# A change to a kernel

A Trainium2 kernel in raw Bass. Each change is traced through the code before it is run; then its result is given, and at the end why.

## The inputs

From the reference program:

~~~python
D_MODEL = 1024
BATCH = 1
SEQ = 512
DEPTH = 1
RET_HEADS = 4
RET_DK = 64
RET_DV = 128
RET_CHUNK = 128
DSA_HEADS = 8
DSA_KV_HEADS = 2
DSA_HD = 64
IDX_HEADS = 8
IDX_HD = 64
TOPK_MAX = 256
Q_BLOCK = 128
N_EXPERTS = 32
TOP_K = 4
D_EXPERT = D_MODEL
SWIGLU_LIMIT = 7.0
SWIGLU_ALPHA = 1.702
MOE_BLOCK = 128
EPS = 1e-6
RET_W = RET_HEADS * RET_DV
DSA_W = DSA_HEADS * DSA_HD
MIX_W = RET_W + DSA_W
IN_SPLITS = (RET_HEADS * RET_DK,
             RET_HEADS * RET_DK,
             RET_W,
             RET_W,
             DSA_HEADS * DSA_HD,
             DSA_KV_HEADS * DSA_HD,
             DSA_KV_HEADS * DSA_HD,
             IDX_HEADS * IDX_HD,
             IDX_HD,
             IDX_HEADS)
IN_COLS = sum(IN_SPLITS)
kernel_name = 'hybrid_retention_dsa_moe_layer'
_drawn_inputs = setup_inputs
def setup_inputs(seed: int = 0) -> dict:
    key = jax.random.key(seed)
    ks = jax.random.split(key, 16)
    f32 = jnp.float32
    def nrm(k, shape, scale):
        return jax.random.normal(k, shape, f32) * scale
    return {
        'x': nrm(ks[0], (BATCH, SEQ, D_MODEL), 1.0),
        'c': nrm(ks[1], (BATCH, D_MODEL), 1.0),
        'ada_w': nrm(ks[2], (DEPTH, D_MODEL, 6 * D_MODEL), 0.5 * D_MODEL ** -0.5),
        'ada_b': nrm(ks[3], (DEPTH, 6 * D_MODEL), 0.02),
        'norm1_g': 1.0 + nrm(ks[4], (DEPTH, D_MODEL), 0.02),
        'w_in': nrm(ks[5], (DEPTH, D_MODEL, IN_COLS), D_MODEL ** -0.5),
        'mix_scale': 1.0 + nrm(ks[6], (DEPTH, MIX_W), 0.02),
        'w_o': nrm(ks[7], (DEPTH, MIX_W, D_MODEL), MIX_W ** -0.5),
        'norm2_g': 1.0 + nrm(ks[8], (DEPTH, D_MODEL), 0.02),
        'router_w': nrm(ks[9], (DEPTH, D_MODEL, N_EXPERTS), D_MODEL ** -0.5),
        'router_b': nrm(ks[10], (DEPTH, N_EXPERTS), 0.01),
        'w_gu': nrm(ks[11], (DEPTH, N_EXPERTS, D_MODEL, 2 * D_EXPERT), D_MODEL ** -0.5),
        'b_gu': nrm(ks[12], (DEPTH, N_EXPERTS, 2 * D_EXPERT), 0.01),
        'w_down': nrm(ks[13], (DEPTH, N_EXPERTS, D_EXPERT, D_MODEL), D_EXPERT ** -0.5),
        'b_down': nrm(ks[14], (DEPTH, N_EXPERTS, D_MODEL), 0.01),
        'final_g': 1.0 + nrm(ks[15], (D_MODEL,), 0.02),
    }
def setup_inputs(seed=0):
    import zlib
    import numpy as np
    out = dict(_drawn_inputs(seed))
    spreads = {}
    factors = {'norm1_g': 3.105,
     'mix_scale': 6.937,
     'norm2_g': 11.527,
     'router_b': 21.462,
     'b_gu': 43.538,
     'b_down': 180.167,
     'final_g': 22.802}
    for name, (base, spread) in spreads.items():
        noise = np.random.default_rng([zlib.crc32(name.encode()), seed]).standard_normal(out[name].shape)
        drawn = base * np.exp(spread * noise) if base else spread * noise
        out[name] = __import__('jax').numpy.asarray(drawn.astype(out[name].dtype))
    for name, factor in factors.items():
        out[name] = (out[name] * factor).astype(out[name].dtype)
    return out
~~~

## The kernel

This version passes the check below. Parts that the changes do not touch are left out, as marked.

~~~python
import math
from contextlib import ExitStack
import numpy as np
import concourse.bass as bass
from concourse import mybir
ALU = mybir.AluOpType
ACT = mybir.ActivationFunctionType
AX = mybir.AxisListType
F32 = mybir.dt.float32
F32R = mybir.dt.float32r
BF16 = mybir.dt.bfloat16
I32 = mybir.dt.int32
U32 = mybir.dt.uint32
P = 128
D = 1024
S = 512
T = S // P
# ... lines 18 to 22 left out
N_SEL = min(256, S // 4)
E = 32
K = 4
# ... lines 26 to 28 left out
CAP = P
BLOCKS = S // CAP
OVER = (S * K) // (CAP + 1)
# ... lines 32 to 37 left out
SLOT = 2048
SLOTS = 6
SEQUENCE = "A" * 8 + "WWWBBBWBWBBW" + "BWBBW" * 2 + "BBWBWB" + "OOOO"
LOAD_A, LOAD_W, LOAD_B, LOAD_O = [[n for n, m in enumerate(SEQUENCE) if m == which] for which in "AWBO"]
assert [n % SLOTS for n in LOAD_O] == [0, 1, 2, 3]
GU, DN = 8, 4
CHUNKS = GU + DN
PARTS = 4
HALF = SLOT // 2
AHEAD = 4
A_VEC = 0
A_HT = A_VEC + 1
A_IK = A_HT + KD
A_IQ = A_IK + 1
A_IT = A_IQ + 4
A_AK = A_IT + 1
A_AV = A_AK + 1
A_AQ = A_AV + 1
A_VT = A_AQ + 1
A_RQ = A_VT + 4
A_RK = A_RQ + 2
A_M0 = A_RK + 2
A_RV = A_M0 + 1
A_M1 = A_RV + 2 * T
A_MIX = A_M1 + 1
A_H2 = A_MIX
D_RG = 0
D_RS = D_RG + T
D_WO = D_RS + T * RH
AFTER_MIX = ["o00", "o01", "o10", "o11", "o20", "l0", "o21", "l1", "c0", "o30", "l2", "c1", "o31", "c2", "l3", "c3"]
SMALL = [name for name in AFTER_MIX if name[0] != "o"]
D_ = {name: D_WO + n for n, name in enumerate(AFTER_MIX)}
W_HALVES = 24
KEY_COLS = HD + IH
def parts_through(h):
    return max(h, 1)
PAIRS = [(q, 4 + (q ^ 1)) for q in range(4)]
STEPS = 4 * T
SUM_BANKS = [2, 4, 6, 0]
# ... lines 77 to 88 stand in the diff
def chunk_wide(n):
    i, c = divmod(n + DN, CHUNKS)
    if n < GU:
        return wide(0)
    return wide(i) if i < E and c < GU else wide(i - 1)
MAIN_CHUNKS = CHUNKS * E
SPLIT_CHUNKS = [n for n in range(MAIN_CHUNKS) if chunk_wide(n)]
RAW_CHUNKS = MAIN_CHUNKS - len(SPLIT_CHUNKS)
def splits_before(n):
    if isinstance(n, int) and n < MAIN_CHUNKS:
        return sum(m < n for m in SPLIT_CHUNKS)
    return n - RAW_CHUNKS
def wides_before(i):
    return ORDER[:i].count("H") if isinstance(i, int) and i <= E else i - N_NARROW
def narrows_before(i):
    return ORDER[:i].count("L")
SPLIT_EVERY = 3
H_DVE = 5
def build(nc, x, c, ada_w, ada_b, norm1_g, w_in, mix_scale, w_o, norm2_g, router_w, router_b,
          w_gu, b_gu, w_down, b_down, final_g, out):
    x = x.rearrange("b s d -> (b s) d")
    out = out.rearrange("b s d -> (b s) d")
    ada_w, w_in, w_o, router_w = ada_w[0], w_in[0], w_o[0], router_w[0]
    w_gu, b_gu, w_down, b_down = w_gu[0], b_gu[0], w_down[0], b_down[0]
    xn2_dram = nc.dram_tensor("xn2_rows", (S, D), F32, kind="Internal").ap()
    g_dram = nc.dram_tensor("g_rows", (2, D), F32, kind="Internal").ap()
    sum_dram = nc.dram_tensor("sum_rows", (S, D), F32, kind="Internal").ap()
    bias_g_dram = nc.dram_tensor("bias_g_parts", (4, E, 3, 512), BF16, kind="Internal").ap()
    b_rows_dram = nc.dram_tensor("b_rows_parts", (4, E, 256), F32, kind="Internal").ap()
    gate_dram = nc.dram_tensor("gate_rows", (S * K, 1), F32, kind="Internal").ap()
    ctx = ExitStack()
    with ctx:
        def sb(name, shape, dt=F32):
            return ctx.enter_context(nc.sbuf_tensor(name, shape, dt))
        def sem(name):
            return ctx.enter_context(nc.semaphore(name))
        banks = ctx.enter_context(nc.psum_tensor("bank", [P, 4096], F32))
        bank = [banks[:, 512 * i:512 * i + 512] for i in range(8)]
        ring = sb("ring", [P, SLOTS * SLOT])
# ... lines 128 to 131 left out
        def view(at, *dims):
            n = int(np.prod(dims))
            assert at + n <= AREA, (at, dims)
# ... lines 135 to 140 left out
        iqT = view(0, 4, S)
        rqT, rkT = view(0, 2, S), view(1024, 2, S)
        ikT = view(2048, S)
        akT = view(2560, S)
        aqT = view(3072, 4, S)
        rv = view(5120, T, 512)
        rgs = view(7168, T, 512)
        mrow, g_vals = view(12320, 2, S), view(13344, S)
        av = view(9216, T, 128)
        iw = view(9728, T, IH)
        iwT = view(16672, S)[HD:KEY_COLS, :]
        avT = view(7168, S)
        xn = view(3072, T, D)
        h_whole = [view(0 if k < 4 else 7168, 4, S)[:, k % 4, :] for k in range(KD)]
        RS_W = [S - P * m for m in range(T)]
        RS_AT = [sum(RS_W[:m]) for m in range(T)]
        rs = view(9760, 2, sum(RS_W))
        pr = view(9760, 4, 2, S)
        NEG_AT = [0, 128, 384, 768]
        neg = view(13856, 1280)
        rel = view(15136, 3, S)
# ... lines 162 to 164 left out
        decay = view(15136, RH, S)
        rsig = view(9760, T, S)
# ... lines 167 to 172 left out
        isq = view(11264, 2 * K, P)
        isl = view(12288, 2 * K, P)
        first_slots = view(7680, T, P)
        first_rank = view(8192, T)
        zeros = view(8256, S // 2).bitcast(BF16)
# ... lines 178 to 195 left out
        ident = sb("ident", [P, P])
        ones = sb("ones", [P, P])
        dist = sb("dist", [P, S])
        future = sb("future", [P, S])
        iota_p = dist[:, 0:P]
        after = dist[:, P:2 * P]
        vec_in = view(0, P)[0:72, :]
        eid = sb("eid", [P, 1])
        tok4 = sb("tok4", [P, T * K])
# ... lines 205 to 224 left out
        idxf = sb("idxf", [P, T * K])
        dgate = sb("dgate", [P, T, K])
        gates = sb("gates", [P, T, K])
        rank = sb("rank", [P, T * K])
        blk = sb("blk", [P, T * K])
# ... lines 230 to 239 left out
        e_hi = sb("e_hi", [P, PARTS, SLOT], F32R)
        tail_at = area_at + (nc.sbuf_base - area_at) % 512
        e_lo_at = [nc.sbuf_base, nc.sbuf_base + 4 * SLOT, tail_at, tail_at + 4 * SLOT]
        e_lo = [nc.alloc_sbuf_tensor_at(f"e_lo{n}", [P, SLOT], F32R, offset=at) for n, at in enumerate(e_lo_at)]
        act_hi = nc.alloc_sbuf_tensor_at("act_hi", [P, KD, P], F32R, offset=tail_at + 4 * 5632)
        act_lo = nc.alloc_sbuf_tensor_at("act_lo", [P, KD, P], F32R, offset=tail_at + 4 * 6656)
        with ExitStack() as first:
            h_lo = first.enter_context(nc.sbuf_tensor("h_lo", [P, KD, S], F32R))
            h_hi = first.enter_context(nc.sbuf_tensor("h_hi", [P, KD, S], F32R))
            beyond_h = -(-nc.sbuf_base // 32) * 32
        ring_more = sb("ring_more", [P, 2 * SLOT])
        b_raw = ring_more[:, 0:512]
        b_part = ring_more[:, 768:768 + 3 * 256].bitcast(BF16).rearrange("p (j n) -> p j n", j=3)
        with ExitStack() as second:
            hT = second.enter_context(nc.sbuf_tensor("hT", [P, KD, S], F32))
            ro = hT[:, 0:4, :].rearrange("p t (h e) -> p t h e", h=RH)
        last_actT = nc.alloc_sbuf_tensor_at("last_actT", [P, 4, P], F32, offset=-(-nc.sbuf_base // 32) * 32)
        x_hi = sb("x_hi", [P, KD, P], F32R)
        x_lo = sb("x_lo", [P, KD, P], F32R)
        routes = sb("routes", [P, 1736])
        expert_at = sb("expert_at", [1, E], I32)
        tie, load_rank, keep_rows = [nc.alloc_sbuf_tensor_at(name, [P, E], F32, offset=beyond_h + 4 * E * n)[:]
                                     for n, name in enumerate(("tie", "load_rank", "keep_rows"))]
        gate_t = routes[:, 0:128]
        b_rows = ring[:, 4 * SLOT:4 * SLOT + D]
        last_token_of = routes[:, 768:773]
        hot = routes[:, 0:512].rearrange("p (n e) -> p n e", e=E)
        gate_of = routes[:, 640:768].rearrange("p (t e) -> p t e", e=E)
        gate_rows = routes[:, 640:768]
        hotC = routes[:, 512:640].rearrange("p (n e) -> p n e", e=E)
        hot32 = routes[:, 1024:1152].rearrange("p (t e) -> p t e", e=E)
        gate, gate_last = future[:, 65:66], future[:, 67:68]
        aidx = future[:, 66:67].bitcast(U32)
        tabT = routes[:, 1280:1408]
        tab = routes[:, 1408:1536]
        dstf, empty = routes[:, 1536:1584], routes[:, 1584:1632]
        dst_i, tok_i = routes[:, 1632:1680].bitcast(I32), routes[:, 1680:1736].bitcast(I32)
        consts_ready, late_consts = sem("consts_ready"), sem("late_consts")
        small_in, key_doubled, query_in = sem("small_in"), sem("key_doubled"), [sem("query_in0"), sem("query_in1")]
# ... lines 279 to 284 stand in the diff
        ada_used = sem("ada_used")
        silu_ready, rest_used, mrow_ready = sem("silu_ready"), sem("rest_used"), sem("mrow_ready")
        g_ready = sem("g_ready")
        w_hi_ready, w_lo_ready, rg_half = sem("w_hi_ready"), sem("w_lo_ready"), sem("rg_half")
        wo_used = sem("wo_used")
        act_full, act_taken = sem("act_full"), sem("act_taken")
        dve_full, dve_taken = sem("dve_full"), sem("dve_taken")
        dve_step, act_step, pool_step = sem("dve_step"), sem("act_step"), sem("pool_step")
        csig_ready = sem("csig_ready")
        rms_root, rms_inv = sem("rms_root"), sem("rms_inv")
        xn_ready = sem("xn_ready")
        h_copied, h_hi_ready, h_lo_ready = sem("h_copied"), sem("h_hi_ready"), sem("h_lo_ready")
        mod_full = sem("mod_full")
        key_copied = sem("key_copied")
        affine_ready = sem("affine_ready")
        score_full, score_taken = sem("score_full"), sem("score_taken")
        scores_read = sem("scores_read")
        rel_added, rgsig_ready = sem("rel_added"), sem("rgsig_ready")
        decay_raw, decay_ready = sem("decay_raw"), sem("decay_ready")
        g_bias_in, g_stored = sem("g_bias_in"), sem("g_stored")
        g1_in = sem("g1_in")
        ro_full, ro_taken, ro_summed, ret_ready = (sem("ro_full"), sem("ro_taken"), sem("ro_summed"),
                                                   sem("ret_ready"))
        ret_turned, ret_taken = sem("ret_turned"), sem("ret_taken")
        scales_ready = sem("scales_ready")
        logits_full, logits_taken, prob_ready = sem("logits_full"), sem("logits_taken"), sem("prob_ready")
        inv_ready, norm_ready, turned_full = sem("inv_ready"), sem("norm_ready"), sem("turned_full")
        turned_even, turned_odd = sem("turned_even"), sem("turned_odd")
        values_full, values_taken = sem("values_full"), sem("values_taken")
        x2_ready, xn2_ready, xn2_stored = sem("x2_ready"), sem("xn2_ready"), sem("xn2_stored")
        router_in = sem("router_in")
        hot_ready = sem("hot_ready")
        places_ready, places_used = sem("places_ready"), sem("places_used")
        table_in, table_full = sem("table_in"), sem("table_full")
# ... lines 319 to 341 left out
        def slot(n):
            s = n % SLOTS
            return ring[:, s * SLOT:(s + 1) * SLOT]
# ... lines 345 to 347 left out
            if h == 0:
                return wcols(LOAD_W[0], KEY_COLS)
            return wcols(LOAD_W[h // 2])[:, :, (h % 2) * P:(h % 2 + 1) * P]
        def split_half(parts, h):
            width = KEY_COLS if h == 0 else P
            return parts[:, h % AHEAD, 0:KD * width].rearrange("p (k n) -> p k n", k=KD)
        def raw(s):
            return ring[:, s * SLOT:(s + 1) * SLOT]
        QUERY = [A_AQ] + [A_VT + 1 + m for m in range(3)]
        HALF_PRODUCT = [A_IK, A_IK] + [A_IQ + m for m in range(4)] + [A_AK, A_AV] + QUERY
        HALF_PRODUCT += [A_RQ, A_RQ + 1, A_RK, A_RK + 1]
        def half_done(h):
            if h < len(HALF_PRODUCT):
                return act_full, HALF_PRODUCT[h] + 1
            if h < 18:
                return rg_half, 1
            if h < 20:
                return dve_full, D_RG + T
            return act_full, A_RV + T * ((h - 20) // 2 + 1)
        def abank(j):
            return bank[-j % 3]
        def hbank(k):
            return bank[1 + k % 7]
        def dbank(j):
            if j >= D_WO:
                name = AFTER_MIX[j - D_WO]
                return bank[6 + int(name[2])] if name[0] == "o" else bank[5 if SMALL.index(name) % 2 else 3]
            return bank[3] if j == D_RG + T - 1 else bank[4 + j % 3]
        class Opening:
            def __init__(self, i):
                self.i, self.n0 = i, CHUNKS * i
            def at(self, c):
                return self.n0 + c
            def raw_slot(self, c):
# ... lines 382 to 388 stand in the diff
            def at(self, c):
                return self.i * CHUNKS + (c - DN)
            def raw_slot(self, c):
# ... lines 392 to 398 stand in the diff
        def half_cols(n):
            return slice((n % 2) * 512, (n % 2) * 512 + 512)
        def bias_of(i):
            return bias_pair[i % 2 if isinstance(i, int) and i < E else 0]
        def bias_landed(i):
            if isinstance(i, int) and i < E:
                return g_rows_in[i % 2], 64 * (i // 2 + 1)
            return g_rows_in[0], i * 64 - 64 * (E // 2 - 1)
        block = ctx.enter_context(nc.Block())
        @block.sync
        def _(sp):
            sp.dma_start(cs[:], c.rearrange("o (p k) -> p (o k)", p=P)).then_inc(small_in, 16)
            sp.dma_start(vec_in[0:48, :], ada_b.rearrange("o (j p) -> (o j) p", p=P)).then_inc(small_in, 16)
            sp.dma_start(vec_in[48:56, :], norm1_g.rearrange("o (j p) -> (o j) p", p=P)).then_inc(small_in, 16)
            sp.dma_start(vec_in[56:64, :], norm2_g.rearrange("o (j p) -> (o j) p", p=P)).then_inc(small_in, 16)
            sp.dma_start(vec_in[64:72, :], mix_scale.rearrange("o (j p) -> (o j) p", p=P)).then_inc(small_in, 16)
            for t in range(T):
                sp.dma_start(xs[:, t, :], x[t * P:(t + 1) * P, :]).then_inc(x_in[t], 16)
            def load(n, dst, src):
                sp.dma_start(dst, src).then_inc(landed[n % SLOTS], 16)
            ada = ada_w.rearrange("(p k) n -> p k n", k=KD)
            win = w_in.rearrange("(k p) n -> p k n", p=P)
            wo = w_o.rearrange("(k p) n -> p k n", p=P)
            WIN_COLS = [None, 2304, 2560, 2048, None, None, 0, 256, 1024, 1280, 512, 768]
            def slot_free(n):
                which = SEQUENCE[n]
                if which == "A":
                    sp.wait_ge(ada_used, LOAD_A.index(n) + 1)
                elif which == "B":
                    sp.wait_ge(rest_used, LOAD_B.index(n) + 1)
                elif which == "W":
                    sp.wait_ge(w_lo_ready, parts_through(2 * LOAD_W.index(n) + 1))
            def w_in_load(i, n):
                if i == 0:
                    load(n, wcols(n, KEY_COLS), win[:, :, 2816:2888])
                elif i in (4, 5):
                    d = wcols(n)
                    for a in range(2):
                        for b in range(2):
                            at = 1536 + PAIRS[2 * (i - 4) + a][b] * HD
                            q = sp.dma_start(d[:, :, (2 * a + b) * HD:(2 * a + b + 1) * HD],
                                             win[:, :, at:at + HD])
                            if (a, b) == (1, 1):
                                q.then_inc(landed[n % SLOTS], 16)
                            else:
                                q.then_inc(query_in[i - 4], 16)
                else:
                    at = WIN_COLS[i]
                    load(n, wcols(n), win[:, :, at:at + 256])
            for n, which in enumerate(SEQUENCE):
                if n >= SLOTS:
                    slot_free(n - SLOTS)
                if which == "A":
                    k = LOAD_A.index(n)
                    load(n, slot(n), ada[:, k, 0:2048])
                elif which == "W":
                    w_in_load(LOAD_W.index(n), n)
                elif which == "B":
                    half, k = divmod(LOAD_B.index(n), KD)
                    load(n, slot(n), ada[:, k, 2048 * (half + 1):2048 * (half + 2)])
                else:
                    i = LOAD_O.index(n)
                    load(n, slot(n).rearrange("p (k n) -> p k n", k=2), wo[:, 2 * i:2 * i + 2, :])
# ... lines 462 to 471 stand in the diff
                    sp.wait_ge(chunk_used, before + 1)
                else:
                    sp.wait_ge(lo_ready, splits_before(before) + 1)
            def up_bias(i, e):
                if not isinstance(i, int) or i >= E:
                    sp.wait_ge(bias_used, i)
                elif i > 1:
                    sp.wait_ge(bias_used, i - 1)
                bias_g = bias_of(i)
                for g in range(4):
                    sp.dma_start(bias_g[32 * g:32 * g + 3, :],
                                 bias_g_dram[g, e, :, :]).then_inc(bias_landed(i)[0], 16)
            def opening(i, e):
                period = Opening(i)
                for c in range(GU):
                    if c == 6:
                        if i == 0:
                            sp.wait_ge(bias_stored, 16)
                        up_bias(i, e)
                        if i == 0:
                            up_bias(1, 1)
                    if i > 0 or c >= SLOTS:
                        raw_free(period, c)
                    elif c == 0:
                        sp.wait_ge(rest_used, 2 * KD)
                    elif 2 <= c < 5:
                        sp.wait_ge(wo_used, c - 1)
                    elif c == 5:
                        sp.wait_ge(dve_full, D_["o31"] + 1)
                    gu_chunk(period, c, e)
            def gate_up_chunks(i, e):
                period = Later(i)
                for c in range(GU):
                    raw_free(period, c)
                    gu_chunk(period, c, e)
                    if c == 4 and not isinstance(i, int):
# ... lines 508 to 521 stand in the diff
                sp.dma_start(b_raw[rows, 0:512], b_gu[:, 512 * g:512 * g + 512]).then_inc(bias_in, 16)
            opening(0, 0)
            e_before, e = 0, 1
            for i in range(1, E):
                gate_up_chunks(i, e)
                if i == 1:
                    sp.wait_ge(tables_ready, 1)
                if i + 1 < E:
                    e_next = sp.value_load(expert_at[0:1, i + 1:i + 2], min_val=0, max_val=E - 1)
                    up_bias(i + 1, e_next)
                down_chunks(i, e_before)
                e_before, e = e, e_next
            closing(E, e_before)
            raw_free(Later(E), DN)
            sp.wait_ge(b_rows_stored, 16)
            n_over = sp.value_load(over_i[0:1, 16:17], min_val=0, max_val=OVER)
            with sp.If(n_over > 0):
                e_first = sp.value_load(over_i[0:1, 0:1], min_val=0, max_val=E - 1)
                opening(E, e_first)
                with sp.Fori(E + 1, ITEMS) as i:
                    e = sp.value_load(over_i[0:1, bass.ds(i - E, 1)], min_val=0, max_val=E - 1)
                    e_before = sp.value_load(over_i[0:1, bass.ds(i - (E + 1), 1)], min_val=0, max_val=E - 1)
                    gate_up_chunks(i, e)
                    down_chunks(i, e_before)
                e_last = sp.value_load(over_i[0:1, OVER - 1:OVER], min_val=0, max_val=E - 1)
                closing(ITEMS, e_last)
                sp.wait_ge(lo_ready, splits_before(Later(ITEMS).at(0)))
            for t in range(T):
                sp.dma_start(b_rows[32 * t:32 * t + 32, :].rearrange("e (g n) -> e g n", g=4),
                             b_rows_dram.rearrange("g e n -> e g n")).then_inc(b_rows_in, 16)
            sp.wait_ge(all_scattered, 1)
            for t in range(T):
                sp.dma_start(xs[:, t, :], sum_dram[t * P:(t + 1) * P, :]).then_inc(y_in[t], 16)
            for n in range(2 * T):
                t, cols = n // 2, half_cols(n)
# ... lines 557 to 560 left out
        def _(pool):
# ... lines 562 to 569 left out
            done(nc.gpsimd.affine_select(out=ident[:], in_=ones[:], compare_op=ALU.is_equal, fill=0.0, base=0,
# ... lines 571 to 573 left out
            done(nc.gpsimd.iota(dist[:], pattern=[[1, S]], base=-384, channel_multiplier=-1,
                                allow_small_or_imprecise_dtypes=True))
            done(nc.gpsimd.iota(tok4[:], pattern=[[P * K, T], [1, K]], base=1, channel_multiplier=K,
# ... lines 577 to 581 left out
            for m, pair in enumerate(PAIRS):
                for b, h in enumerate(pair):
# ... lines 584 to 601 left out
            nc.gpsimd.iota(decay[:, RH - 1, :], pattern=[[1, S]], base=0, channel_multiplier=-1,
# ... lines 603 to 647 left out
            last_token, last_row = pool.to_reg(S - 1), pool.to_reg(S * K - 1)
# ... lines 649 to 673 left out
            def load_gates(before, into):
                pool.tensor_copy(sidx[:].bitcast(I32), dst_i[:, before]).then_inc(sidx_ready, 1)
# ... lines 676 to 680 left out
            def add_rows(i, before, rows, early=False):
# ... lines 682 to 685 left out
                pool.tensor_copy(aidx.bitcast(I32), tok_i[:, before]).then_inc(aidx_ready, 1)
# ... lines 687 to 694 left out
            def store(i, before):
                load_gates(before, gate)
                add_rows(i, before, ys)
            def opening(i):
# ... lines 699 to 701 left out
            def steady(i):
# ... lines 703 to 706 left out
                after, before = pool.snap(i + 2), pool.snap(i - 1)
                bring(i, bass.ds(after, 1))
                store(i, bass.ds(before, 1))
# ... lines 710 to 712 left out
            opening(0)
            pool.wait_ge(gates_ready, 1)
            pool.dma_start(gate_dram.rearrange("(t p k) o -> p t (k o)", t=T, k=K), gates[:]).then_inc(gates_stored, 16)
# ... lines 716 to 726 left out
            with pool.If(n_over > 0):
# ... lines 728 to 730 left out
                opening(E)
# ... lines 732 to 736 left out
        def _(a):
# ... lines 738 to 742 left out
            def copy(dst, src, scale=1.0):
                return nc.scalar.activation(dst, src, ACT.Copy, scale=scale)
            def affine(dst, src, scale, bias):
                return nc.scalar.activation(dst, src, ACT.Identity, scale=scale, bias=bias)
# ... lines 747 to 752 left out
            copy(nmax[:, 0, 0:1], ident[:, 0:1]).then_inc(y_ready, 1)
# ... lines 754 to 760 left out
            def w_hi_part(h):
                n = LOAD_W[h // 2]
                if h % 2 == 0:
                    a.wait_ge(landed[n % SLOTS], 16 * (n // SLOTS + 1))
# ... lines 765 to 784 left out
            def take(j, dst, scale=1.0, src=None):
                a.wait_ge(act_full, j + 1)
                copy(dst, abank(j)[:] if src is None else src, scale).then_inc(act_taken, 1)
# ... lines 788 to 822 left out
            def turned_rows(half):
                j = (A_M0, A_M1)[half]
                src = abank(j).rearrange("p (j g r) -> p g j r", j=4, r=32)[:, 2 - 2 * half:4 - 2 * half, :, 0]
                take(j, modB[:, 8 * half:8 * half + 8].rearrange("p (g j) -> p g j", g=2), 1.0, src)
# ... lines 827 to 895 left out
            def hi(period, c):
                n = period.at(c)
                a.wait_ge(*period.landed(c))
                if not isinstance(n, int) or n >= MAIN_CHUNKS:
# ... lines 900 to 902 left out
                copy(e_hi[:, c % PARTS, :], raw(period.raw_slot(c))).then_inc(hi_ready, 1)
# ... lines 904 to 913 left out
            def x_parts(i):
                for half in range(2):
# ... lines 916 to 921 left out
                    if isinstance(i, int) and not wide(i):
# ... lines 923 to 925 left out
            def act_parts(i):
                for half in range(2):
                    a.wait_ge(at_full, i * 2 + (half - 1))
                    if isinstance(i, int) and not wide(i - 1):
# ... lines 930 to 934 left out
            def glu(i, full):
                a.wait_ge(chunk_used, full)
                w = 512 if isinstance(i, int) and not wide(i) else 1024
# ... lines 938 to 942 left out
            def first_opening():
                period, after = Opening(0), Later(1)
                for c in range(PARTS, GU):
# ... lines 946 to 956 left out
                a.wait_ge(chunk_used, period.at(GU))
                copy(x_hi[:, 0:4, :], xgT[:, 0:4, :]).then_inc(xhi_ready, 1)
                glu(0, period.at(GU))
# ... lines 960 to 962 left out
            def opening(i):
                period, after = Opening(i), Later(i + 1)
                for c in range(PARTS, GU):
                    hi(period, c)
                glu(i, period.at(GU))
# ... lines 968 to 970 left out
            def steady(i):
# ... lines 972 to 975 left out
                glu(i, period.at(GU))
# ... lines 977 to 979 left out
            def mixed(i):
                period, after = Later(i), Later(i + 1)
                act_parts(i)
                if wide(i):
                    for c in range(PARTS, GU):
                        hi(period, c)
                early = GU if not wide(i - 1) else CHUNKS if wide(i) else GU + 2
                for c in range(GU, early):
                    hi(period, c)
                glu(i, period.at(GU))
# ... lines 990 to 1020 left out
            with a.If(n_over > 0):
# ... lines 1022 to 1024 left out
                opening(E)
# ... lines 1026 to 1035 left out
        def _(pe):
# ... lines 1037 to 1046 left out
            def have(n):
                pe.wait_ge(landed[n % SLOTS], 16 * (n // SLOTS + 1))
            pe.wait_ge(consts_ready, 1)
            pe.wait_ge(small_in, 16 * 5)
            pe.transpose(abank(A_VEC)[:, 0:72], vec_in, ident[0:72, 0:72]).then_inc(act_full, 1)
# ... lines 1052 to 1068 left out
            def rest_turned(half):
# ... lines 1070 to 1072 left out
                for q in range(4):
                    mm = pe.transpose(abank(j)[:, q * P:(q + 1) * P], mrow[:, half, q * P:(q + 1) * P], ident[:])
# ... lines 1075 to 1080 left out
            for k in range(KD):
                if k == KD - 1:
# ... lines 1083 to 1085 left out
                    for q in range(4):
                        mm = pe.transpose(bank[0][:, q * P:(q + 1) * P], mrow[:, 0, q * P:(q + 1) * P], ident[:])
# ... lines 1088 to 1091 left out
                for t in range(T):
                    mm = pe.transpose(hbank(k)[:, t * P:(t + 1) * P], xn[:, t, k * P:(k + 1) * P], ident[:])
# ... lines 1094 to 1125 left out
            for t in range(T):
                mm = pe.transpose(abank(A_IT)[:, t * IH:(t + 1) * IH], iwT[:, t * P:(t + 1) * P],
                                  ident[HD:KEY_COLS, HD:KEY_COLS])
# ... lines 1129 to 1144 left out
            for t in range(T):
                mm = pe.transpose(abank(A_VT)[:, t * P:(t + 1) * P], avT[:, t * P:(t + 1) * P], ident[:])
# ... lines 1147 to 1154 left out
            def by_token(o, h, t):
                pair, rows = slice(h % AHEAD, h % AHEAD + 2), slice(t * P, (t + 1) * P)
                for k in range(KD):
                    kk = slice(k * P, (k + 1) * P)
                    mm = exact(o.rearrange("p (s n) -> p s n", s=2), h_hi[:, k, rows], h_lo[:, k, rows],
                               w_hi[:, pair, kk], w_lo[:, pair, kk], k == 0, k == KD - 1)
# ... lines 1161 to 1180 left out
            def ret_scores(h):
                lo = HD * (h % 2)
                for m in range(T):
                    j = D_RS + h * T + m
                    dfree(j)
                    pe.matmul(dbank(j)[:, 0:RS_W[m]], rkT[lo:lo + HD, h // 2, m * P:(m + 1) * P],
                              rqT[lo:lo + HD, h // 2, m * P:S], start=True, stop=True).then_inc(dve_full, 1)
# ... lines 1188 to 1216 left out
            def turn_probs(i):
                t = i // 4
                for b, taken in enumerate((turned_even, turned_odd)):
# ... lines 1220 to 1222 left out
                    for m in range(t + 1):
                        mm = pe.transpose(bank[3 + b][:, m * P:(m + 1) * P], pr[:, i % 4, b, m * P:(m + 1) * P],
                                          ident[:])
# ... lines 1226 to 1238 left out
            def turn_retention(t):
                if t >= 2:
                    pe.wait_ge(ret_taken, t - 1)
                for k in range(RH):
                    mm = pe.transpose(bank[6 + t % 2][:, k * P:(k + 1) * P], rgs[:, t, k * P:(k + 1) * P], ident[:])
# ... lines 1244 to 1291 left out
            def turn_rows(t):
                pe.wait_ge(xn2_ready, t + 1)
                for half in range(2):
                    j = A_H2 + 2 * t + half
                    free(j)
                    for q in range(4):
                        at = (4 * half + q) * P
                        mm = pe.transpose(abank(j)[:, q * P:(q + 1) * P], xn2[:, t, at:at + P], ident[:])
# ... lines 1300 to 1325 left out
            def places(t):
# ... lines 1327 to 1329 left out
                for k in range(K):
                    n = (t % 2) * K + k
                    mm = pe.matmul(bank[4][:, 0:P], isl[:, n, :], isq[:, n, :], start=(t == 0 and k == 0),
                                   stop=(t == T - 1 and k == K - 1))
# ... lines 1334 to 1370 left out
            router_logits(3)
            first_rows(2)
            counts(3)
            first_rows(3)
            places(2)
            def table_turned():
                pe.wait_ge(table_in, 1)
                pe.transpose(bank[5][:, 0:P], tabT, ident[:]).then_inc(table_full, 1)
            def table_summed():
                pe.wait_ge(table_in, 2)
                pe.matmul(bank[5][:, P:P + 1], after, flag[:], start=True, stop=True).then_inc(table_full, 1)
            def table_chosen():
                pe.wait_ge(table_in, 3)
                pe.matmul(bank[4][:, 64:64 + E], tab[0:E, :], chosen[0:E, :], start=True, stop=True)
                pe.matmul(bank[4][0:1, 96:96 + E], eid[0:E, :], chosen[0:E, :], start=True, stop=True)
                pe.matmul(bank[4][:, 0:16], tab, sel16[:], start=True, stop=True)
                pe.matmul(bank[4][0:1, 32:48], eid[:], sel16[:], start=True, stop=True)
                pe.matmul(bank[4][0:1, 48:49], ones[:, 0:1], flag[:], start=True, stop=True).then_inc(table_full, 1)
            def beside_first(c):
                if c == 1:
                    places(3)
                if c == 3:
                    table_turned()
                if c == 4:
                    table_summed()
                if c == 6:
                    table_chosen()
                    pe.wait_ge(gathered, 16)
                    for half in range(2):
                        pe.wait_ge(xt_taken, half + 1)
                        x_turn(1, half)
            def x_turn(i, half):
                for q in range(4):
                    k = 4 * half + q
# ... lines 1405 to 1423 stand in the diff
                pe.wait_ge(*bias_landed(i))
                if i is 1:
                    pe.wait_ge(xhi_ready, 3)
                else:
                    pe.wait_ge(xlo_ready, wides_before(i) * 2 + 2)
                if i is not 0:
                    pe.wait_ge(up_ready, i)
                    pe.wait_ge(glu_ready, i)
                bias_g = bias_of(i)
                for b in range(4):
                    rows = slice(32 * b, 32 * b + 3)
                    mm = pe.matmul(bank[b][:], ones_b[rows, :], bias_g[rows, :], start=True, stop=False)
                mm.then_inc(bias_used, 1)
                for c in range(GU):
                    pe.wait_ge(hi_ready, splits_before(period.at(c)) + 1)
                    if i is 1 and c == GU // 2:
                        pe.wait_ge(xlo_ready, 4)
                    for b in range(4):
                        cols = slice(b * 512, b * 512 + 512)
                        hi = e_hi[:, c % PARTS, cols]
                        pe.matmul(bank[b][:], x_hi[:, c, :], hi, start=False, stop=False)
                        if i is 1 and c == 0 and b == 0:
                            pe.wait_ge(xlo_ready, 3)
                        pe.matmul(bank[b][:], x_lo[:, c, :], hi, start=False, stop=False)
                    pe.wait_ge(lo_ready, splits_before(period.at(c)) + 1)
                    for b in range(4):
                        lo = e_lo[c % PARTS][:, b * 512:b * 512 + 512]
                        mm = pe.matmul(bank[b][:], x_hi[:, c, :], lo, start=False, stop=(c == GU - 1))
                    mm.then_inc(chunk_used, 1)
                    if i is 0:
                        beside_first(c)
                    if i is 1 and c == 0:
                        pe.wait_ge(act_ready, 1)
                        act_turn(1, 0)
                        act_turn(1, 1)
            def gate_up_narrow(period):
# ... lines 1460 to 1470 left out
                for c in range(GU):
                    pe.wait_ge(*period.landed(c))
                    w = raw(period.raw_slot(c))
                    for g in range(4):
                        half = slice(NARROW * (g % 2), NARROW * (g % 2) + NARROW)
                        mm = pe.matmul(bank[g // 2][half, :], xgT[:, c, 0:NARROW], w[:, 512 * g:512 * g + 512],
                                       start=False, stop=(c == GU - 1))
                    mm.then_inc(chunk_used, 1)
            def down_narrow(period, c0, out, turned, between=None):
# ... lines 1480 to 1482 left out
                for n in range(DN):
                    pe.wait_ge(*period.landed(c0 + n))
                    w = raw(period.raw_slot(c0 + n))
                    for k in range(2):
                        left = turned[:, 2 * (n % 2) + k, NARROW * (n // 2):NARROW * (n // 2) + NARROW]
                        for q in range(2):
                            mm = pe.matmul(out[NARROW * q:NARROW * q + NARROW, :], left,
                                           w[:, k * D + q * 512:k * D + q * 512 + 512],
                                           start=(n == 0 and k == 0), stop=(n == DN - 1 and k == 1))
# ... lines 1492 to 1494 left out
            def down(period, c0, between=None):
                i = period.i
                if isinstance(i, int) and not wide(i - 1):
# ... lines 1498 to 1501 left out
                for n in range(DN):
# ... lines 1503 to 1521 left out
            def gate_turn():
                pe.wait_ge(gate_of_ready, 1)
                pe.transpose(bank[6][:, 0:P], gate_rows, ident[:]).then_inc(gate_t_full, 1)
            def opening(i):
# ... lines 1526 to 1534 left out
            def turned_taken(i, half):
                if isinstance(i, int) and not wide(i - 1):
# ... lines 1537 to 1539 left out
            def steady(i):
# ... lines 1541 to 1545 left out
                if isinstance(i, int) and not wide(i):
# ... lines 1547 to 1553 left out
                down(period, GU)
# ... lines 1555 to 1559 left out
            def last_steady():
# ... lines 1561 to 1565 left out
                down(period, GU, last_act_turn)
# ... lines 1567 to 1573 left out
            opening(0)
# ... lines 1575 to 1581 left out
            with pe.If(n_over > 0):
# ... lines 1583 to 1588 left out
                opening(E)
# ... lines 1590 to 1615 left out
        def _(v):
# ... lines 1617 to 1654 left out
            for n in range(3 * IH):
# ... lines 1656 to 1659 left out
                stt(out=o, in0=rel[:, n % 3, 0:w], scalar=iw[:, t, h:h + 1],
                    in1=future[:, S - w:S] if h == 0 else o, op0=ALU.mult, op1=ALU.add).then_inc(rel_added, 1)
                v.wait_ge(rel_added, n + 1)
            def lo(period, c):
                v.wait_ge(hi_ready, splits_before(period.at(c)) + 1)
                tt(e_lo[c % PARTS][:], raw(period.raw_slot(c)), e_hi[:, c % PARTS, :].bitcast(F32),
# ... lines 1666 to 1679 left out
            for t in range(1, T):
# ... lines 1681 to 1694 left out
                done(tt(neg[:, NEG_AT[t]:NEG_AT[t] + w], work[:, 0:w], dist[:, S - w:S], ALU.add))
# ... lines 1696 to 1798 left out
            def choose(t):
# ... lines 1800 to 1805 left out
                done(nc.vector.tensor_copy(idxf[:, t * K:(t + 1) * K], idx8[:, t, 0:K]))
                o = hot[:, t * K:(t + 1) * K, :]
                done(tt(o, iota_p[:, 0:E].unsqueeze(1).broadcast_to((P, K, E)),
                        idxf[:, t * K:(t + 1) * K].unsqueeze(2).broadcast_to((P, K, E)), ALU.is_equal))
                nc.vector.tensor_reduce(hot32[:, t, :], o.rearrange("p k e -> p e k"), AX.X,
                                        ALU.add).then_inc(hot_ready, 1)
            def place(t):
                c4 = slice(t * K, (t + 1) * K)
                j = D_[f"c{t}"]
                v.wait_ge(dve_full, j + 1)
                tt(hotC, hot[:, c4, :], dbank(j)[:, 0:E].unsqueeze(1).broadcast_to((P, K, E)),
# ... lines 1817 to 1819 left out
                done(ts(blk[:, c4], rank[:, c4], float(CAP), None, ALU.is_ge))
                for b in range(2, BLOCKS):
                    done(stt(out=blk[:, c4], in0=rank[:, c4], scalar=float(CAP * b), in1=blk[:, c4], op0=ALU.is_ge,
                             op1=ALU.add))
                done(stt(out=rank[:, c4], in0=blk[:, c4], scalar=-float(CAP), in1=rank[:, c4], op0=ALU.mult,
# ... lines 1825 to 1829 left out
                at = (t % 2) * K
                tt(isq[:, at:at + K, :], iota_p.unsqueeze(1).broadcast_to((P, K, P)),
                   blk[:, c4].unsqueeze(2).broadcast_to((P, K, P)), ALU.is_equal)
                for k in range(K):
                    n = t * K + k
# ... lines 1835 to 1866 left out
            tt(dgate[:], top8[:, :, 0:K], top8[:, :, 0:1].broadcast_to((P, T, K)), ALU.subtract).then_inc(gate_diff, 1)
# ... lines 1868 to 1872 left out
            def order_experts():
# ... lines 1874 to 1877 left out
                done(tt(ahead[e, :], load[e, :], ident[e, 0:E], ALU.mult))
# ... lines 1879 to 1882 left out
                done(ts(is_narrow[e, :], my_rank[e, :], float(N_WIDE), None, ALU.is_ge))
# ... lines 1884 to 1887 left out
            def lists(at, end):
                r = slice(at, end)
                done(ts(empty[:, r], dstf[:, r], 0.0, float(8 * S), ALU.is_equal, ALU.mult))
# ... lines 1891 to 1912 left out
            tt(gates[:], gates[:], ri[:, 0:T].unsqueeze(2).broadcast_to((P, T, K)), ALU.mult).then_inc(gates_ready, 1)
# ... lines 1914 to 1922 left out
            def clip(i, full):
                v.wait_ge(chunk_used, full)
                w = 512 if isinstance(i, int) and not wide(i) else 1024
                ts(uc[:, 0:w], banks[:, w:2 * w], LIMIT + 1.0, 1.0 - LIMIT, ALU.min, ALU.max).then_inc(up_ready, 1)
            def swiglu(i):
                v.wait_ge(up_ready, i + 1)
                v.wait_ge(glu_ready, i + 1)
                w = 512 if isinstance(i, int) and not wide(i) else 1024
# ... lines 1931 to 1944 left out
            def rows_out(i, full):
# ... lines 1946 to 1949 left out
                if isinstance(i, int) and not wide(i - 1):
# ... lines 1951 to 1954 left out
            def first_opening():
                after = Later(1)
                clip(0, GU)
# ... lines 1958 to 1962 left out
            def opening(i):
                period, after = Opening(i), Later(i + 1)
                for c in range(PARTS, GU):
                    lo(period, c)
                clip(i, period.at(GU))
# ... lines 1968 to 1971 left out
            def steady(i):
# ... lines 1973 to 1978 left out
                clip(i, period.at(GU))
# ... lines 1980 to 1985 left out
            def mixed(i):
# ... lines 1987 to 1992 left out
                chunks = [c for c in range(6, CHUNKS) if (wide(i) if c < GU else wide(i - 1))]
                held = [c for c in chunks if c >= (CHUNKS - 1 if wide(i) else GU + 2)]
# ... lines 1995 to 1997 left out
                clip(i, period.at(GU))
# ... lines 1999 to 2010 left out
            def gate_sums():
                v.wait_ge(gates_ready, 1)
                done(tt(hot, hot, gates.rearrange("p t k -> p (t k)").unsqueeze(2).broadcast_to((P, T * K, E)),
                        ALU.mult))
                for t in range(T):
                    o = nc.vector.tensor_reduce(gate_of[:, t, :],
                                                hot[:, t * K:(t + 1) * K, :].rearrange("p k e -> p e k"), AX.X, ALU.add)
# ... lines 2018 to 2035 left out
            with v.If(n_over > 0):
# ... lines 2037 to 2040 left out
                opening(E)
# ... lines 2042 to 2065 left out
_INS = ["x", "c", "ada_w", "ada_b", "norm1_g", "w_in", "mix_scale", "w_o", "norm2_g", "router_w",
        "router_b", "w_gu", "b_gu", "w_down", "b_down", "final_g"]
_OUTS = [((1, S, D), "float32")]
# ... lines 2069 to 2083 left out
~~~

## The check

Each version is built for the chip and then run in the instruction-level simulator with its race detector on. The run must end, and the outputs must be finite and agree with the reference within bounds. A version can fail by a data race, a semaphore race, a deadlock, NaN or inf, wrong values, a read of memory that it has not written, or a refusal by the build. The simulator fills memory that was never written with NaN and refuses most reads of bytes that still belong to an earlier tile.

## Change 1, to the kernel above

~~~diff
--- before.py
+++ after.py
@@ -77,12 +77,11 @@
 TURN_LAG, VALUE_LAG = 2, 3
 OUT_UNITS = [(t, n, two) for t in range(T) for n in range(4) for two in range(2)]
 BESIDE = [1 if 4 <= i < STEPS else 2 if i >= STEPS else 0 for i in range(STEPS + VALUE_LAG)]
-ORDER = "HH" + "LHLHLHHLHLHLHHLHLHLHHLHLHHLHLL"
+ORDER = "HH" + "LHLLHLLHLLHLLHLLHLLLLLLLLLLLLL"
 NARROW = 64
 assert len(ORDER) == E and ORDER[:2] == "HH" and ORDER[-1] == "L"
 N_WIDE = ORDER.count("H")
 N_NARROW = E - N_WIDE
-assert (N_WIDE - 1) * (CAP + 1) > S * K
 LOAD_RANK = [ORDER[:p].count("H") if m == "H" else N_WIDE + ORDER[:p].count("L") for p, m in enumerate(ORDER)]
 def wide(i):
     return i >= E or ORDER[i] == "H"
@@ -279,6 +278,7 @@
         x_in = [sem(f"x_in{t}") for t in range(T)]
         landed = [sem(f"landed{i}") for i in range(SLOTS)]
         raw_in = [sem(f"raw_in{i}") for i in range(SLOTS)]
+        down_in = [sem(f"down_in{i}") for i in range(DN // 2)]
         hi_ready, lo_ready, chunk_used = sem("hi_ready"), sem("lo_ready"), sem("chunk_used")
         bias_used, upper_moved, order_consts = sem("bias_used"), sem("upper_moved"), sem("order_consts")
         xhi_ready, xlo_ready = sem("xhi_ready"), sem("xlo_ready")
@@ -382,7 +382,8 @@
                 return (c + 4) % SLOTS
             def landed(self, c):
                 s = self.raw_slot(c)
-                return raw_in[s], 16 * ((self.n0 + c + 4) // SLOTS + (1 if s >= 4 else 0))
+                before = (2 if s >= 4 else 1) + (E - 1) * (2 if s < 2 else 1) if self.i else 0
+                return raw_in[s], 16 * (before + c // SLOTS + 1)
         class Later:
             def __init__(self, i):
                 self.i = i
@@ -392,7 +393,14 @@
                 return c % SLOTS
             def landed(self, c):
                 s = c % SLOTS
-                return raw_in[s], self.i * 32 + 16 * (c // SLOTS + (1 if s >= 4 else 0))
+                i, opening = self.i, 2 if s >= 4 else 1
+                if isinstance(i, int) and i <= E:
+                    if c >= GU or i == E:
+                        return down_in[c % DN // 2], 16 * i
+                    return raw_in[s], 16 * (opening + (i - 1) * (2 if s < 2 else 1) + c // SLOTS + 1)
+                if c >= GU or isinstance(i, int):
+                    return down_in[c % DN // 2], i * 16 - 16
+                return raw_in[s], i * (32 if s < 2 else 16) + 16 * (2 * opening - (4 if s < 2 else 2) + c // SLOTS + 1)
         def rows_of(t):
             rows = ring[:, t * K * D:(t + 1) * K * D] if t < T - 1 else ring_more[:]
             return rows.rearrange("p (k d) -> p k d", k=K)
@@ -462,10 +470,13 @@
             def gu_chunk(period, c, e):
                 s = period.raw_slot(c)
                 sp.dma_start(raw(s), w_gu[e, c * P:(c + 1) * P, :]).then_inc(raw_in[s], 16)
-            def down_chunk(period, c, q, e):
+            def down_pair(period, c, pair, e):
                 s = period.raw_slot(c)
-                src = w_down[e, 2 * q * P:(2 * q + 2) * P, :].rearrange("(p k) n -> p k n", k=2)
-                sp.dma_start(raw(s).rearrange("p (k n) -> p k n", k=2), src).then_inc(raw_in[s], 16)
+                raw_free(period, c)
+                raw_free(period, c + 1)
+                src = w_down[e, 4 * pair * P:(4 * pair + 4) * P, :].rearrange("(p k) n -> p k n", k=4)
+                dst = ring[:, s * SLOT:(s + 2) * SLOT].rearrange("p (k n) -> p k n", k=4)
+                sp.dma_start(dst, src).then_inc(down_in[pair], 16)
             def raw_free(period, c):
                 before = period.at(c) - SLOTS
                 if isinstance(before, int) and before < MAIN_CHUNKS and not chunk_wide(before):
@@ -508,14 +519,12 @@
                         up_bias(i, e)
             def down_chunks(i, e_before):
                 period = Later(i)
-                for q in range(DN):
-                    raw_free(period, GU + q)
-                    down_chunk(period, GU + q, q, e_before)
+                for pair in range(DN // 2):
+                    down_pair(period, GU + 2 * pair, pair, e_before)
             def closing(i, e_before):
                 period = Later(i)
-                for q in range(DN):
-                    raw_free(period, q)
-                    down_chunk(period, q, q, e_before)
+                for pair in range(DN // 2):
+                    down_pair(period, 2 * pair, pair, e_before)
             sp.wait_ge(act_taken, A_RV + 2 * T)
             for g in range(4):
                 rows = slice(32 * g, 32 * g + 32)
@@ -1405,19 +1414,18 @@
                     mm = pe.transpose(bank[6 + half][:, q * P:(q + 1) * P], xg[:, k * P:(k + 1) * P], ident[:])
                 mm.then_inc(xt_full, 1)
             def turn_narrow(half):
-                pairs = act[:, 0:512].rearrange("p (q f k) -> p q k f", q=2, k=2)
+                fours = act[:, 0:512].rearrange("p (f k) -> p k f", k=4)
                 for k in range(2):
-                    mm = pe.transpose(bank[6 + half][:, k * P:(k + 1) * P], pairs[:, half, k, :], ident[:])
+                    mm = pe.transpose(bank[6 + half][:, k * P:(k + 1) * P], fours[:, 2 * half + k, :], ident[:])
                 mm.then_inc(at_full, 1)
             def act_turn(i, half):
                 pe.wait_ge(xt_taken, i * 2 + (half + 1))
                 if isinstance(i, int) and not wide(i - 1):
                     turn_narrow(half)
                     return
-                pairs = act.rearrange("p (q f k) -> p q k f", q=DN, k=2)
+                fours = act.rearrange("p (q f k) -> p q k f", q=2, k=4)
                 for q in range(4):
-                    mm = pe.transpose(bank[6 + half][:, q * P:(q + 1) * P], pairs[:, 2 * half + q // 2, q % 2, :],
-                                      ident[:])
+                    mm = pe.transpose(bank[6 + half][:, q * P:(q + 1) * P], fours[:, half, q, :], ident[:])
                 mm.then_inc(at_full, 1)
             def gate_up(period):
                 i = period.i
~~~

### Trace

1. The hunks in order.
 - `ORDER` changes and the assert on `N_WIDE` goes. This alters `wide`, `SPLIT_CHUNKS`, `LOAD_RANK` and `N_NARROW`.
 - `down_in`, two new semaphores.
 - `Opening.landed` and `Later.landed`: new targets on `raw_in` and `down_in`.
 - `down_chunk` becomes `down_pair`: two ring slots per DMA, `w_down` rows grouped by four.
 - `down_chunks` and `closing` loop over two pairs.
 - `turn_narrow` and `act_turn`: stride-4 views of `act` into banks 6 and 7.

2. `ORDER`. "HH" plus `LH`, five `LLH` and thirteen `L` is 32 letters, ending in L, so the remaining asserts hold. `N_WIDE` is 8 and `N_NARROW` is 24. The dropped assert would read 7 * 129 = 903 > 2048, which is false. Does an L after an L break `mixed`? There `early = GU if not wide(i - 1)` makes `range(GU, GU)` empty, and the printed DVE `chunks` list is empty. The old order ended "LL", so the case existed. The narrow semaphore counts go through `narrows_before` and `wides_before`, which are derived from `ORDER`. The printed counts follow.

3. Capacity under the new order. Narrow experts take `xgT[:, c, 0:NARROW]`, 64 rows. The mean load is 512 * 4 / 32 = 64. `is_narrow` is `my_rank >= N_WIDE`, so ranks 8 to 31 are narrow. Unless the ninth largest load is at most 64 and the largest at most 128, some list must go to the overflow items under `If(n_over > 0)`. How `flag` is formed is left out, but rows past 64 have no other printed path. Previously 17 experts were wide, so the eighteenth load mattered. The overflow path is now much more likely to run, and its counts need care.

4. Slot adjacency. Later chunks 8, 9, 10, 11 use `c % SLOTS` = 2, 3, 4, 5; pair 0 writes slots 2 and 3, pair 1 writes 4 and 5. Closing chunks 0 to 3 use slots 0, 1 and 2, 3. A pair is 2 * 2048 = 4096 columns, which is k=4 times D=1024. Source and destination are both [128, 4, 1024]. The DMA is legal and inside the ring.

5. Freeing. `raw_free(period, c)` and `raw_free(period, c + 1)` wait for chunks six earlier: for c=8, chunks 2 and 3 of the same period; for closing c=2, chunks 8 and 9 of the period before. Could waiting for two frees before one DMA deadlock? The earlier chunks are gate-up chunks, or down chunks already issued, and their consumption does not need the new pair. No cycle is printed.

6. `raw_in` counts in the main loop. Opening 0 gives slots 4 and 5 two increments and slots 0 to 3 one. Opening c=0 (slot 4) waits 16, c=6 waits 32, c=2 (slot 0) waits 16. Later(1) c=0: 16 * (1 + 0 + 0 + 1) = 32, correct; c=6: 48. Later(2) c=0: 64, after 16 + 32 + 16. Later(1) c=4: 48 on slot 4, after 32 + 16. Each count agrees with its producer.

7. `down_in` in the main loop. `c % DN // 2` gives 0, 0, 1, 1. Period 1 waits 16, period 16 waits 256, period 31 waits 496, and closing at E waits 512. The producers are `down_chunks` for i = 1..31 and `closing(E, ...)`: 32 increments of 16, so 512. This agrees.

8. `raw_in` in the overflow. Opening(E) starts from slot 4 with `before` = 2 + 31 = 33; c=0 waits 34 * 16, correct. For Later(33) c=0 the earlier increments are 1 + 62 + 1 = 64, so 65 is needed; the formula gives 33 * 32 + 16 * (2 - 4 + 0 + 1) = 1040 = 65 * 16. Slot 2 is 1 + 31 + 1 = 33 before and needs 34; 33 * 16 + 16 * (2 - 2 + 1) = 544 = 34 * 16. Both agree.

9. `down_in` in the overflow. The loop is `sp.Fori(E + 1, ITEMS)`, and `bass.ds(i - E, 1)` confirms that i really starts at 33. After the main closing the value is 512. Period 33 issues the 33rd pair, so its data has landed at 528. The reader's target is `i * 16 - 16` = 512. That value was already reached by the main closing, so the wait orders nothing. Could another wait stand in? `hi` runs `a.wait_ge(*period.landed(c))` and then reads `raw(period.raw_slot(c))`; the printed lines put no other DMA completion before it. A middle trip, i = 40, waits 624 where 640 is needed. The Trainium skill's DMA page says that only the full completion increment shows that the data has landed. So ACT may read slots 2 to 5 while the DMA writes them, and DVE's `lo` reads the same raw slot behind `hi_ready`. This is a data race whenever overflow items run.

10. Down-weight layout. `w_down` row 512 * pair + 4p + k sits in slot s for k = 0, 1 and in s + 1 for k = 2, 3. For a wide expert, `fours[:, half, q, :]` is feature 512 * half + 4f + q, placed at block 4 * half + q. Chunk n, part k is block 2n + k = 4 * (n // 2) + 2 * (n % 2) + k, the same row set, if `down` still pairs blocks in order (its body is left out).

11. Narrow layout. Gate-up puts features 0-511 on partitions 0-63 and 512-1023 on 64-127. `fours[:, 2 * half + k, :]` is column 4f + k' with k' = 2 * half + k. `down_narrow` reads `turned[:, 2 * (n % 2) + k, NARROW * (n // 2) ...]`, so row group n // 2 is the pair and k' matches. Half 0 now reads all 512 columns of `act` instead of 256. Is all of it written? The printed user waits `act_ready` once and then turns both halves, so one release covers the whole of `act`; the steady wait is left out. The transpose inputs are SBUF fp32 at element alignment with a stride of four elements, and the output banks are unchanged.

12. Weighing. The main path closes: slots, layouts and counts agree. The certain fault is step 9, confined to `If(n_over > 0)`. Whether it is met turns on the routed loads: eight wide experts against a mean load of 64 make narrow lists over 64 rows likely, though loads are data and cannot be formed here. More than 15 overflow lists would also fail. The forecast is a data race on the ring in the overflow's first down period; if no list overflows, the version passes, and its riskiest new access is then the paired down load, closed by `16 * i` on `down_in`.

Verdict before the run: it fails with a data race (chance of passing: 45 in 100).

### Result

The version failed with a semaphore race.

~~~text
SemaphoreRace: PE (I-10821) waits for semaphore $122 down_in0 >= 496, which can be met by SP (I-2948) (incremented it to 496) and also by SP (I-2962) (incremented it to 512): on hardware the wait may pass after either.
~~~

## Trying a fix

PE waits at `down_in0 >= 496`, 16 * 31, for pair 0 of period 31. The SP increment to 512 is `closing(E, ...)`. `Later(E).at(0)` is 380, so `down_pair` there frees only chunks 374 and 375, gate-up chunks 6 and 7 of period 31; it waits for neither PE's wait nor the load counted to 496. Pair 1 has the same slip, on `down_in[1]`. The new `closing` lines set this off. Closing needs counts whose earlier users it does free: `raw_in` of its own slots. One load per slot, keeping rows of four, also serves `Later(E + 1)` and the last loop trip, which likely look ahead slot by slot. `down_in` then has i - 1 increments in overflow period i, which also cures step 9.

~~~diff
--- before.py
+++ after.py
@@ -383,5 +383,5 @@
             def landed(self, c):
                 s = self.raw_slot(c)
-                before = (2 if s >= 4 else 1) + (E - 1) * (2 if s < 2 else 1) if self.i else 0
+                before = 2 + (E - 1) * (2 if s < 2 else 1) if self.i else 0
                 return raw_in[s], 16 * (before + c // SLOTS + 1)
         class Later:
@@ -396,10 +396,10 @@
                 i, opening = self.i, 2 if s >= 4 else 1
                 if isinstance(i, int) and i <= E:
-                    if c >= GU or i == E:
+                    if c >= GU:
                         return down_in[c % DN // 2], 16 * i
                     return raw_in[s], 16 * (opening + (i - 1) * (2 if s < 2 else 1) + c // SLOTS + 1)
-                if c >= GU or isinstance(i, int):
+                if c >= GU:
                     return down_in[c % DN // 2], i * 16 - 16
-                return raw_in[s], i * (32 if s < 2 else 16) + 16 * (2 * opening - (4 if s < 2 else 2) + c // SLOTS + 1)
+                return raw_in[s], i * (32 if s < 2 else 16) + 16 * ((0 if s < 2 else opening + 1) + c // SLOTS)
         def rows_of(t):
             rows = ring[:, t * K * D:(t + 1) * K * D] if t < T - 1 else ring_more[:]
@@ -524,6 +524,10 @@
             def closing(i, e_before):
                 period = Later(i)
-                for pair in range(DN // 2):
-                    down_pair(period, 2 * pair, pair, e_before)
+                for q in range(DN):
+                    raw_free(period, q)
+                    s, pair, k0 = period.raw_slot(q), q // 2, 2 * (q % 2)
+                    src = w_down[e_before, 4 * pair * P:(4 * pair + 4) * P, :].rearrange("(p k) n -> p k n", k=4)
+                    sp.dma_start(raw(s).rearrange("p (k n) -> p k n", k=2),
+                                 src[:, k0:k0 + 2, :]).then_inc(raw_in[s], 16)
             sp.wait_ge(act_taken, A_RV + 2 * T)
             for g in range(4):
~~~

Each closing load now follows the use of its slot's previous chunk, so no earlier wait on that `raw_in` is open. Slots 0 and 1 reach 64 loads and slots 2 and 3 reach 33, as the formula asks at E. Overflow targets become 2i, i + 2 and i + 3 loads, and `down_in` i - 1. The risk is a left-out user of these counts, or narrow lists beyond what the overflow items hold, which the first fault hid. Chance of passing: 70 in 100.

The patched version passed the check.

The run confirms the ordering of the closing loads and the main path's counts; the patched version was not run on a chip. The patch cures the fault. It gives up the paired load in both closings and keeps it in `down_chunks`. The overflow formulas are not proven, since no message shows that overflow items ran. The look-ahead slot by slot was a guess at left-out lines.

## Why change 1 failed

The rule that decides: an increment that a wait did not count is safe when ordered after the wait, or after the increments that the wait counted. It rests on the Trainium skill's DMA page too: only the full increment shows that data has landed, and two DMAs in flight on one semaphore can fill each other's count.

Before the change each slot had its own `raw_in[s]`, raised again only after that slot's previous contents had been used. In the periods before, paired loads are safe: pair 0 of period i + 1 waits for that period's chunks 2 and 3, whose own loads waited until chunks 8 and 9 of period i had been used or split.

A chip would be harmed: early completions of the closing load could fill the count, and PE could read slot 2 before all of its weights land.

The trace in hindsight. Step 7 ended "so 512. This agrees" after totalling increments. It assumed that a correct total makes each wait safe. Step 5 had the needed fact, the wait six chunks back, but tested it only for deadlock. Step 12's "The main path closes" is false, and so is its claim that the version passes if no list overflows: the reported race is on the main path, and it is a semaphore race, not the forecast data race.

Smaller statements are also wrong. In step 3, the old `ORDER` has 18 wide experts, not 17, so the nineteenth load mattered. In step 11, half 0 reads 256 columns spread over the 512, not all 512. Step 8's sums for `Later(33)` use the branch that the loop's register takes. Its "Both agree" missed that `opening(E)` builds `Later(i + 1)` from a Python integer, which `isinstance(i, int)` sent to `down_in` even for c=0.

Step 9's arithmetic holds, but its stale wait sits under `If(n_over > 0)` and is not what was reported. The patched version lacks it: with both closings on `raw_in`, the load of period 33 brings `down_in[0]` from 496 to 512, the target.

To carry over. When DMAs to different buffers are moved onto one shared semaphore, check for each pair of consecutive DMAs of which a wait counts the first and not the second that the second is ordered after the reader's wait for the first, or after the full increments that the wait counted; matching totals do not show that.
